# A change to a kernel

A Trainium2 kernel in raw Bass for eight cores. Each change is traced through the code before it is run; then its result is given, and at the end why.

## The inputs

From the reference program:

~~~python
D_MODEL = 2048
BATCH = 16
SEQ = 256
DEPTH = 1
DEC_BATCH = 4
DEC_SEQ = 2048
PAST_LEN = 256
GRID_W = 64
ATT_HEAD_DIM = 64
V_HEAD_DIM = 2 * ATT_HEAD_DIM
ATT_WIDTH = D_MODEL // 2
N_ATT_HEADS = ATT_WIDTH // V_HEAD_DIM
QK_WIDTH = N_ATT_HEADS * 2 * ATT_HEAD_DIM
SGU_WIDTH = D_MODEL // 2
SGU_GROUP_DIM = 128
N_SGU_GROUPS = SGU_WIDTH // SGU_GROUP_DIM
CHUNK = 128
MIX_WIDTH = ATT_WIDTH + SGU_WIDTH
IN_WIDTH = 2 * QK_WIDTH + ATT_WIDTH + 2 * SGU_WIDTH
D_FF = 4 * D_MODEL
Q_BLOCK = 128
ROPE_BASE = 10000.0
EPS = 1e-6
kernel_name = "hybrid_diffattn_sgu_dit_step"
def setup_inputs(seed: int = 0) -> dict:
    key = jax.random.key(seed)
    ks = jax.random.split(key, 24)
    f32 = jnp.float32
    nrm = lambda k, s, sc: jax.random.normal(k, s, f32) * sc
    L, D = DEPTH, D_MODEL
    return {
        "x_prompt": nrm(ks[0], (BATCH, SEQ, D), 1.0),
        "x_sample": nrm(ks[1], (DEC_BATCH, DEC_SEQ, D), 1.0),
        "cache_k": nrm(ks[2], (DEC_BATCH, L, PAST_LEN, N_ATT_HEADS, 2, ATT_HEAD_DIM), 1.0),
        "cache_v": nrm(ks[3], (DEC_BATCH, L, PAST_LEN, N_ATT_HEADS, V_HEAD_DIM), 1.0),
        "c": nrm(ks[4], (DEC_BATCH, D), 1.0),
        "c_ctx": nrm(ks[5], (D,), 1.0),
        "w_ada": nrm(ks[6], (L, D, 6 * D), 0.5 * D ** -0.5),
        "b_ada": nrm(ks[7], (L, 6 * D), 0.02),
        "norm1_w": 1.0 + nrm(ks[8], (L, D), 0.02),
        "norm2_w": 1.0 + nrm(ks[9], (L, D), 0.02),
        "w_in": nrm(ks[10], (L, D, IN_WIDTH), D ** -0.5),
        "q_norm_w": 1.0 + nrm(ks[11], (L, ATT_HEAD_DIM), 0.02),
        "k_norm_w": 1.0 + nrm(ks[12], (L, ATT_HEAD_DIM), 0.02),
        "lambda_q1": nrm(ks[13], (L, ATT_HEAD_DIM), 0.1),
        "lambda_k1": nrm(ks[14], (L, ATT_HEAD_DIM), 0.1),
        "lambda_q2": nrm(ks[15], (L, ATT_HEAD_DIM), 0.1),
        "lambda_k2": nrm(ks[16], (L, ATT_HEAD_DIM), 0.1),
        "subln_w": 1.0 + nrm(ks[17], (L, V_HEAD_DIM), 0.02),
        "sgu_norm_w": 1.0 + nrm(ks[18], (L, SGU_WIDTH), 0.02),
        "w_s": nrm(ks[19], (L, N_SGU_GROUPS, CHUNK, CHUNK), CHUNK ** -0.5),
        "b_s": 1.0 + nrm(ks[20], (L, N_SGU_GROUPS, CHUNK), 0.01),
        "w_o": nrm(ks[21], (L, MIX_WIDTH, D), MIX_WIDTH ** -0.5),
        "w_ff1": nrm(ks[22], (L, D, D_FF), D ** -0.5),
        "w_ff2": nrm(ks[23], (L, D_FF, D), D_FF ** -0.5),
    }
~~~

## The kernel

This version passes the check below. Parts that the changes do not touch are left out, as marked.

~~~python
import math
from contextlib import ExitStack
import numpy as np
import concourse.bass as bass
import concourse.mybir as mybir
from concourse.bass_utils import run_bass_kernel_spmd
F32 = mybir.dt.float32
BF16 = mybir.dt.bfloat16
AF = mybir.ActivationFunctionType
ALU = mybir.AluOpType
D = 2048
NCORES = 8
EPS = 1e-6
LAM_INIT = 0.8 - 0.6 * math.exp(-0.3 * 0)
NTOK = 1536
NALL = 2560
NKEY = 2816
HALF = 768
class _Node:
    __slots__ = ("eng", "signal", "dma")
class Sched:
    def __init__(self, nc, es):
# ... lines 23 to 25 left out
        self.esem = {e: es.enter_context(nc.semaphore("c_" + e)) for e in self.eng}
# ... lines 27 to 32 left out
    def _wait(self, eng, sem_name, sem, val):
        if self.waited[eng].get(sem_name, 0) >= val:
            return
        self.eng[eng].wait_ge(sem, val)
        self.waited[eng][sem_name] = val
    def add(self, eng, fn, reads=(), writes=(), key=None):
# ... lines 39 to 53 left out
        ins = fn(self.eng[eng])
# ... lines 55 to 57 left out
        if key is not None:
            name = "d_" + str(key)
            if name not in self.dsem:
                self.dsem[name] = self.es.enter_context(self.nc.semaphore(name))
# ... lines 62 to 75 left out
    def fence(self):
        out = []
        for f in self.eng:
            if self.cnt[f] > 0:
                nd = _Node()
                nd.eng, nd.dma, nd.signal = f, False, ("c_" + f, self.esem[f], self.cnt[f])
                out.append(nd)
        for name, sem in self.dsem.items():
            nd = _Node()
            nd.eng, nd.dma, nd.signal = "sp", True, (name, sem, 16 * self.dcnt[name])
            out.append(nd)
        return out
    def nodes(self, keys):
        out = {}
        for k in keys:
            w = self.last_w.get(k)
            if w is not None:
                out[id(w)] = w
            for nd in self.readers.get(k, ()):
                out[id(nd)] = nd
        return list(out.values())
    def seed(self, keys, nodes):
        for k in keys:
            self.readers[k] = list(nodes)
    def barrier(self, engines=("pe", "act", "dve", "pool", "sp")):
        for e in engines:
            for f in self.eng:
                if self.cnt[f] > 0:
                    self._wait(e, "c_" + f, self.esem[f], self.cnt[f])
            for name, sem in self.dsem.items():
                self._wait(e, name, sem, 16 * self.dcnt[name])
        self.last_w = {}
        self.readers = {}
class Bump:
    def __init__(self, t, off, end):
        self.t, self.off, self.end = t, off, end
    def take(self, n, dt=BF16):
        w = n * (2 if dt == F32 else 1)
        assert self.off + w <= self.end, (self.off, w, self.end)
        ap = self.t[:, self.off:self.off + w]
        self.off += w
        return ap.bitcast(F32) if dt == F32 else ap
class Ring:
    def __init__(self, name, tiles):
        self.name = name
        self.tiles = tiles
        self.i = 0
    def next(self):
        j = self.i % len(self.tiles)
        self.i += 1
        return self.tiles[j], (self.name, j)
def build_program():
    nc = bass.Bass("TRN2", target_bir_lowering=False)
    def din(name, shape):
        return nc.dram_tensor(name, list(shape), F32, kind="ExternalInput").ap()
    def dout(name, shape):
        return nc.dram_tensor(name, list(shape), F32, kind="ExternalOutput").ap()
# ... lines 133 to 143 left out
    gsc = nc.dram_tensor("gate_rows", [4, D], F32)
    def flat(t):
        return t.rearrange("p k n -> p (k n)")
    def xrows(tt):
        if tt < 4:
            return xp[tt * 128:(tt + 1) * 128, :]
        return xs[(tt - 4) * 128:(tt - 3) * 128, :]
    def yrows(tt):
        if tt < 4:
            return yp[tt * 128:(tt + 1) * 128, :]
        return ys[(tt - 4) * 128:(tt - 3) * 128, :]
    top = ExitStack()
    _body(nc, top, locals())
    return nc
def _body(nc, top, L):
    globals().update({k: v for k, v in L.items() if k not in ("nc", "top")})
    with top:
        S = Sched(nc, top)
        A = S.add
        def sbt(es, name, shape, dt=F32):
            return es.enter_context(nc.sbuf_tensor(name, list(shape), dt))
        def pst(es, name, shape, dt=F32):
            return es.enter_context(nc.psum_tensor(name, list(shape), dt))
        pg = Ring("pg", [pst(top, "pg%d" % i, [128, 512]) for i in range(2)])
        pS = Ring("pS", [pst(top, "pS%d" % i, [128, 512]) for i in range(2)])
        pO = [pst(top, "pO%d" % i, [128, 512]) for i in range(2)]
        pTf = [pst(top, "pT%d" % i, [128, 512]) for i in range(2)]
        pTb = [t[:].bitcast(BF16) for t in pTf]
        pT = Ring("pT", pTb)
        p6_tiles = [pg.tiles[0], pg.tiles[1], pS.tiles[0], pS.tiles[1], pO[0], pO[1]]
        p6_names = [("pg", 0), ("pg", 1), ("pS", 0), ("pS", 1), ("pO", 0), ("pO", 1)]
        p6_i = [0]
        def p6_next():
            j = p6_i[0] % 6
            p6_i[0] += 1
            return p6_tiles[j], p6_names[j]
        identb = sbt(top, "identb", [128, 128], BF16)
        identf = sbt(top, "identf", [128, 128])
        bones = sbt(top, "bones", [128, 128], BF16)
        perm = sbt(top, "perm", [128, 128], BF16)
        epsc = sbt(top, "epsc", [128, 1])
        A1 = sbt(top, "A1", [128, 16, 2]); S1 = sbt(top, "S1", [128, 16, 2])
        A2 = sbt(top, "A2", [128, 16, 2]); S2 = sbt(top, "S2", [128, 16, 2])
        scT = sbt(top, "scT", [128, 16, 2], BF16)
        nw2_t = sbt(top, "nw2_t", [128, 16])
        attT = sbt(top, "attT", [128, 8, NTOK], BF16)
        shr = sbt(top, "shr", [128, 16384], BF16)
        def sguT_ap(g, c0, n):
            return shr[:, g * NTOK + c0:g * NTOK + c0 + n]
        qkw_t = sbt(top, "qkw_t", [128, 2])
        neglam = sbt(top, "neglam", [128, 1])
        subw = sbt(top, "subw", [128, 128])
        st_a = Ring("st_a", [sbt(top, "st_a%d" % i, [128, 8]) for i in range(4)])
        st_b = Ring("st_b", [sbt(top, "st_b%d" % i, [128, 8]) for i in range(4)])
        A("pool", lambda e: e.dma_start(out=identb[:], in_=c_ident), writes=["identb"], key="identb")
        A("sp", lambda e: e.dma_start(out=identf[:], in_=c_ident), writes=["identf"], key="identf")
# ... lines 200 to 206 left out
        with ExitStack() as p0:
            lam_t = sbt(p0, "lam_t", [128, 256]); lam_p = sbt(p0, "lam_p", [128, 128]); lam_s = sbt(p0, "lam_s", [128, 4])
            A("sp", lambda e: e.dma_start(out=lam_t[:], in_=lamv), writes=["lam_t"], key="lam_t")
            for j in range(2):
# ... lines 211 to 213 left out
                A("dve", lambda e, j=j: e.reduce_sum(out=lam_s[:, j:j + 1], in_=lam_p[:, j * 64:(j + 1) * 64], axis=mybir.AxisListType.X),
                  reads=[("lam_p", j)], writes=[("lam_s", j)])
                A("act", lambda e, j=j: e.activation(out=lam_s[:, 2 + j:3 + j], in_=lam_s[:, j:j + 1], func=AF.Exp),
                  reads=[("lam_s", j)], writes=[("lam_e", j)])
            A("dve", lambda e: e.tensor_tensor(out=neglam[:], in0=lam_s[:, 3:4], in1=lam_s[:, 2:3], op=ALU.subtract),
# ... lines 219 to 234 left out
                def mm(e, wt=wt, pt=pt):
                    for kc in range(16):
                        ins = e.matmul(pt[0:2, :], lhsT=scT[:, kc, :], rhs=wt[:, kc, :], start=(kc == 0), stop=(kc == 15))
                    return ins
# ... lines 239 to 244 left out
                def tr(e, pt=pt, chunk=chunk):
                    for kc in range(16):
                        c0 = chunk * D + kc * 128
                        ins = e.transpose(pt[:, kc * 2:kc * 2 + 2], mod[0:2, c0:c0 + 128], identf[0:2, 0:2])
                    return ins
# ... lines 250 to 256 left out
        MODC = [("modc", i) for i in range(2)]
# ... lines 258 to 267 left out
        def norm_tr(xn, xnr, Acol, Scol, r, dst, dst_res, col0):
            for q in range(2):
                pt, pr = pT.next()
                def tr(e, pt=pt, q=q):
                    for j in range(8):
                        kc = q * 8 + j
                        ins = e.transpose(pt[:, j * 128:(j + 1) * 128], xn[:, kc * 128:(kc + 1) * 128], identb[:])
                    return ins
                A("pe", tr, reads=[xnr, "identb"], writes=[pr])
                for j in range(8):
                    kc = q * 8 + j
                    if q == 0:
                        A("act", lambda e, pt=pt, j=j, kc=kc: e.activation(out=dst(kc, col0, 128), in_=pt[:, j * 128:(j + 1) * 128], func=AF.Identity,
                                                                          bias=Scol[:, kc, r:r + 1], scale=Acol[:, kc, r:r + 1]),
                          reads=[pr] + MODC, writes=[(dst_res, kc)])
                    else:
                        A("dve", lambda e, pt=pt, j=j, kc=kc: e.tensor_scalar(out=dst(kc, col0, 128), in0=pt[:, j * 128:(j + 1) * 128],
                                                                             scalar1=Acol[:, kc, r:r + 1], scalar2=Scol[:, kc, r:r + 1],
                                                                             op0=ALU.mult, op1=ALU.add),
                          reads=[pr] + MODC, writes=[(dst_res, kc)])
        with ExitStack() as pf:
            hT_own = sbt(pf, "hT_own", [128, 16, NTOK], BF16)
            def hTs(kc, c0, n):
                if c0 < NTOK:
                    return hT_own[:, kc, c0:c0 + n]
                return shr[:, kc * 1024 + (c0 - NTOK):kc * 1024 + (c0 - NTOK) + n]
            with ExitStack() as pn:
                xt_ring = Ring("xt", [sbt(pn, "xt%d" % i, [128, D]) for i in range(2)])
                xn_ring = Ring("xn", [sbt(pn, "xn%d" % i, [128, D], BF16) for i in range(2)])
                prev = None
                for tt in range(20):
# ... lines 299 to 301 left out
                    if prev is not None:
                        norm_tr(prev[0], prev[1], A1, S1, 0 if prev[2] < 4 else 1, hTs, ("hT", prev[2]), prev[2] * 128)
                    prev = cur
                norm_tr(prev[0], prev[1], A1, S1, 1, hTs, ("hT", prev[2]), prev[2] * 128)
                S.barrier()
            ARENA = 50700
            arena = sbt(pf, "arena", [128, ARENA], BF16)
            if True:
                ar = Bump(arena, 0, ARENA)
                def tk3(a_, b_, dt=BF16):
                    return ar.take(a_ * b_, dt).rearrange("p (a b) -> p a b", b=b_)
                wsm = Ring("wsm", [tk3(16, 128) for i in range(5)])
                W_END = ar.off
                cosT = ar.take(2048); sinT = ar.take(2048)
                A("pool", lambda e: e.dma_start(out=cosT[:], in_=c_cos), writes=["cosT"], key="cosT")
                A("pool", lambda e: e.dma_start(out=sinT[:], in_=c_sin), writes=["sinT"], key="sinT")
                qz = [tk3(2, NTOK) for p in range(2)]
                kT = [ar.take(NKEY) for p in range(2)]
                vv = [tk3(22, 130) for p in range(2)]
                ckb = Ring("ckb", [tk3(2, 128) for i in range(2)])
                wa2 = Ring("wa2", [tk3(16, 128) for i in range(2)])
                mch = Ring("mch", [ar.take(128, F32)[0:2, :] for i in range(2)])
                badaT_t = ar.take(64, F32)
                tf = Ring("tf", [ar.take(512, F32) for i in range(4)])
                tb_ring = Ring("tbf", [ar.take(512) for i in range(4)])
                PT_ring = Ring("PT", [ar.take(512) for i in range(4)])
                o_raw = [tk3(4, 130, F32) for c in range(2)]
                a0_b = [tk3(2, 128, F32) for b in range(2)]
                o_b = [tk3(2, 128, F32) for b in range(2)]
                on_b = [tk3(2, 128) for b in range(2)]
                A("sp", lambda e: e.dma_start(out=badaT_t[:], in_=badaT), writes=["badaT_t"], key="badaT_t")
                for p in range(2):
                    A("dve", lambda e, p=p: e.memset(qz[p][64:128, 0, :], 0.0), writes=[("qpad", p, 0)])
                    A("dve", lambda e, p=p: e.memset(qz[p][0:64, 1, :], 0.0), writes=[("qpad", p, 1)])
                    A("dve", lambda e, p=p: e.memset(vv[p][:, :, 128:130], 1.0), writes=[("vones", p)])
                s_ring = Ring("pS", [pS.tiles[0], pS.tiles[1]])
                pj_tiles = [pg.tiles[0], pg.tiles[1], pTf[1]]
                pj_names = [("pg", 0), ("pg", 1), ("pT", 1)]
                pj_i = [0]
                pm, pmb, pmr = pTf[0], pTb[0], ("pT", 0)
                def pj_next():
                    j = pj_i[0] % 3
                    pj_i[0] += 1
                    return pj_tiles[j], pj_names[j]
                class Posts:
                    def __init__(self):
                        self.t = 0
                        self.q = []
                        self.n = 0
                    def post(self, delay, fn):
                        self.q.append((self.t + delay, self.n, fn))
                        self.n += 1
                    def tick(self):
                        self.t += 1
                        while True:
                            due = [x for x in self.q if x[0] <= self.t]
                            if not due:
                                return
                            x = min(due)
                            self.q.remove(x)
                            x[2]()
                    def flush(self):
                        while self.q:
                            self.tick()
                FP = Posts()
                MP = Posts()
                pm_held = [None]
                def pm_free():
                    fn, pm_held[0] = pm_held[0], None
                    if fn is not None:
                        fn()
                def pm_use(emit, consume):
                    pm_free()
                    emit()
                    pm_held[0] = consume
                    FP.post(1, lambda: pm_free() if pm_held[0] is consume else None)
                wslab = {}
                def w_dma(h, kind):
                    wt, wr = wsm.next()
                    row = {"q": 0, "k": 8, "v": 16}[kind] + h
                    A("pool", lambda e: e.dma_start(out=flat(wt[:]), in_=w_in[row, :, :]), writes=[wr], key=wr)
                    wslab[(h, kind)] = (wt, wr)
                def c_dma(h):
                    kt, kr = ckb.next()
                    A("pool", lambda e: e.dma_start(out=kt[:], in_=ck[:, h * 128:(h + 1) * 128].rearrange("(t p) n -> p t n", p=128)), writes=[kr], key=kr)
                    wslab[(h, "c")] = (kt, kr)
                ada_slots = {}
                ada_i = [0]
                def ada_dma(k):
                    wt, wr = wa2.next()
                    A("pool", lambda e: e.dma_start(out=flat(wt[:]), in_=w_adaB[k, :, :]), writes=[wr], key=wr)
                    ada_slots[k] = (wt, wr)
                def ada_unit():
                    k = ada_i[0]
                    if k >= 64:
                        return
                    ada_i[0] += 1
                    ci, j = k // 16, k % 16
                    wt, wr = ada_slots.pop(k)
                    if ci < 2:
                        dst = S2 if ci == 0 else A2
                        def mm(e):
                            for kc in range(16):
                                ins = e.matmul(pm[:, 0:2], lhsT=wt[:, kc, :], rhs=scT[:, kc, :], start=(kc == 0), stop=(kc == 15))
                            return ins
                        pm_use(lambda: A("pe", mm, reads=[wr, "scT"], writes=[pmr]),
                               lambda: A("dve", lambda e: e.tensor_tensor(out=dst[:, j, :], in0=pm[:, 0:2], in1=badaT_t[:, ci * 32 + 2 * j:ci * 32 + 2 * j + 2], op=ALU.add),
                                         reads=[pmr, "badaT_t"], writes=[("modc2", ci, j)]))
                        if k == 31:
                            def fin():
                                for r in range(2):
                                    A("dve", lambda e, r=r: e.scalar_tensor_tensor(out=A2[:, :, r], in0=A2[:, :, r], scalar=1.0, in1=nw2_t[:], op0=ALU.add, op1=ALU.mult),
                                      reads=[("modc2", 1, jj) for jj in range(16)] + ["nw2_t"], writes=[("modc2", 1, jj) for jj in range(16)])
                            FP.post(2, fin)
                    else:
                        gi = ci - 2
                        mt, mr = mch.next()
                        A("sp", lambda e: e.dma_start(out=mt[:], in_=badaG[gi, :, j * 128:(j + 1) * 128]), writes=[mr], key=mr)
                        def mm(e):
                            for kc in range(16):
                                ins = e.matmul(pm[0:2, 0:128], lhsT=scT[:, kc, :], rhs=wt[:, kc, :], start=(kc == 0), stop=(kc == 15))
                            return ins
                        def fin():
                            A("dve", lambda e: e.tensor_tensor(out=mt[:], in0=pm[0:2, 0:128], in1=mt[:], op=ALU.add), reads=[pmr, mr], writes=[mr])
                            A("sp", lambda e: e.dma_start(out=gsc[2 * gi:2 * gi + 2, j * 128:(j + 1) * 128], in_=mt[:]), reads=[mr], writes=[("gsc", gi, j)], key=("gsc", k % 2))
                        pm_use(lambda: A("pe", mm, reads=[wr, "scT"], writes=[pmr]), fin)
                    if k + 2 < 64:
                        FP.post(2, lambda: ada_dma(k + 2))
                def blk_chain(h, kind, tb, pt, pr):
                    p = h % 2
                    wcol = 0 if kind == "q" else 1
                    c0 = tb * 512
                    st = {}
                    def c1():
                        sq, sqr = tb_ring.next()
                        A("act", lambda e: e.activation(out=sq[:], in_=pt[:], func=AF.Square), reads=[pr], writes=[sqr])
                        st["sq"] = (sq, sqr)
                    def c2():
                        sq, sqr = st["sq"]
                        pm_use(lambda: A("pe", lambda e: e.matmul(pm[:], lhsT=bones[:], rhs=sq[:], start=True, stop=True), reads=[sqr, "bones"], writes=[pmr]), c3)
                    def c3():
                        rs, rsr = tf.next()
                        A("act", lambda e: e.activation(out=rs[:], in_=pm[:], func=AF.Ln, bias=epsc[:, 0:1], scale=1.0), reads=[pmr, "epsc"], writes=[rsr])
                        A("act", lambda e: e.activation(out=rs[:], in_=rs[:], func=AF.Exp, scale=-0.5), reads=[rsr], writes=[rsr])
                        st["rs"] = (rs, rsr)
                    def c4():
                        rs, rsr = st["rs"]
                        zt, zr = tf.next() if tb == 0 else tb_ring.next()
                        A("dve", lambda e: e.scalar_tensor_tensor(out=zt[:], in0=pt[:], scalar=qkw_t[:, wcol:wcol + 1], in1=rs[:], op0=ALU.mult, op1=ALU.mult),
                          reads=[pr, rsr, "qkw"], writes=[zr])
                        st["z"] = (zt, zr)
                    def c5():
                        zt, zr = st["z"]
                        if tb == 0:
                            if kind == "q":
                                for c in range(2):
                                    A("act", lambda e, c=c: e.activation(out=qz[p][64 * c:64 * c + 64, c, 0:512], in_=zt[64 * c:64 * c + 64, :], func=AF.Copy),
                                      reads=[zr], writes=[("q", p, c, 0)])
                            else:
                                A("dve", lambda e: e.tensor_copy(out=kT[p][:, 0:512], in_=zt[:]), reads=[zr], writes=[("kT", p, 0)])
                                def tr(e):
                                    for j in range(4):
                                        ins = e.transpose(pm[:, j * 128:(j + 1) * 128], zt[:, j * 128:(j + 1) * 128], identf[:])
                                    return ins
                                pm_use(lambda: A("pe", tr, reads=[zr, "identf"], writes=[pmr]), c7)
                            return
                        A("pe", lambda e: e.matmul(pt[:], lhsT=perm[:], rhs=zt[:], start=True, stop=True), reads=[zr, "perm"], writes=[pr])
                        t1, t1r = tf.next()
                        r0 = (tb - 1) * 512
                        A("pool", lambda e: e.tensor_tensor(out=t1[:], in0=zt[:], in1=cosT[:, r0:r0 + 512], op=ALU.mult), reads=[zr, "cosT"], writes=[t1r])
                        st["t1"] = (t1, t1r)
                    def c7():
                        so, sor = tf.next()
                        A("act", lambda e: e.activation(out=so[:], in_=pm[:], func=AF.Copy), reads=[pmr], writes=[sor])
                        A("sp", lambda e: e.dma_start(out=sk[:, h * 128:(h + 1) * 128].rearrange("(t p) n -> p t n", p=128), in_=so[:].rearrange("p (t n) -> p t n", n=128)),
                          reads=[sor], key=sor)
                    def c6():
                        if tb == 0:
                            return
                        t1, t1r = st["t1"]
                        t2, t2r = tf.next()
                        r0 = (tb - 1) * 512
                        A("dve", lambda e: e.tensor_tensor(out=t2[:], in0=pt[:], in1=sinT[:, r0:r0 + 512], op=ALU.mult), reads=[pr, "sinT"], writes=[t2r])
                        if kind == "k":
                            A("dve", lambda e: e.tensor_tensor(out=kT[p][:, c0:c0 + 512], in0=t1[:], in1=t2[:], op=ALU.add), reads=[t1r, t2r], writes=[("kT", p, tb)])
                        else:
                            for c in range(2):
                                A("dve", lambda e, c=c: e.tensor_tensor(out=qz[p][64 * c:64 * c + 64, c, c0:c0 + 512], in0=t1[64 * c:64 * c + 64, :], in1=t2[64 * c:64 * c + 64, :],
                                                                        op=ALU.add), reads=[t1r, t2r], writes=[("q", p, c, tb)])
                    for d, fn in ((1, c1), (2, c2), (4, c4), (5, c5), (6, c6)):
                        FP.post(d, fn)
                def fill(h):
                    p = h % 2
                    def tick():
                        FP.tick()
                    def blk(kind, tb):
                        wt, wr = wslab[(h, kind)]
                        pt, pr = pj_next()
                        for u in range(4):
                            tick()
                            def mm(e, u=u):
                                for kc in range(4 * u, 4 * u + 4):
                                    ins = e.matmul(pt[:], lhsT=wt[:, kc, :], rhs=hTs(kc, tb * 512, 512), start=(kc == 0), stop=(kc == 15))
                                return ins
                            A("pe", mm, reads=[wr] + [("hT", tb * 4 + j) for j in range(4)], writes=[pr])
                            if u == 3:
                                blk_chain(h, kind, tb, pt, pr)
                            yield
                    def vgrp(tb):
                        wt, wr = wslab[(h, "v")]
                        pt, pr = pj_next()
                        for u in range(4):
                            tick()
                            def mm(e, u=u):
                                for kc in range(16):
                                    ins = e.matmul(pt[:, u * 128:(u + 1) * 128], lhsT=hTs(kc, tb * 512 + u * 128, 128), rhs=wt[:, kc, :], start=(kc == 0), stop=(kc == 15))
                                return ins
                            A("pe", mm, reads=[wr] + [("hT", tb * 4 + u)], writes=[pr])
                            if u == 3:
                                def ev():
                                    A("act", lambda e: e.activation(out=vv[p][:, tb * 4:tb * 4 + 4, 0:128], in_=pt[:].rearrange("p (t n) -> p t n", n=128), func=AF.Copy),
                                      reads=[pr], writes=[("vv", p, tb)])
                                    if tb == 0:
                                        so, sor = tf.next()
                                        A("act", lambda e: e.activation(out=so[:], in_=pt[:], func=AF.Copy), reads=[pr], writes=[sor])
                                        A("sp", lambda e: e.dma_start(out=sv[:, h * 128:(h + 1) * 128].rearrange("(t p) n -> p t n", p=128), in_=so[:].rearrange("p (t n) -> p t n", n=128)),
                                          reads=[sor], key=sor)
                                FP.post(1, ev)
                            yield
                    def cache():
                        tick()
                        kt, kr = wslab[(h, "c")]
                        def tr(e):
                            for j in range(2):
                                ins = e.transpose(pmb[:, j * 128:(j + 1) * 128], kt[:, j, :], identb[:])
                            return ins
                        pm_use(lambda: A("pe", tr, reads=[kr, "identb"], writes=[pmr]),
                               lambda: A("dve", lambda e: e.tensor_copy(out=kT[p][:, NALL:NKEY], in_=pmb[:, 0:256]), reads=[pmr], writes=[("kT", p, 5)]))
                        yield
                    def ada(n):
                        if h == 0:
                            return
                        for _ in range(n):
                            tick()
                            ada_unit()
                            yield
                    A("pool", lambda e: e.dma_start(out=vv[p][:, 20:22, 0:128], in_=cv[:, h * 128:(h + 1) * 128].rearrange("(t p) n -> p t n", p=128)),
                      writes=[("vv", p, 5)], key=("cvv", p))
                    yield from blk("k", 1)
                    yield from ada(1)
# ... lines 552 to 566 left out
                    yield from ada(1)
                    yield from vgrp(3)
                    yield from blk("k", 3)
                    yield from ada(1)
                    yield from vgrp(4)
                    yield from blk("k", 4)
                    if h + 1 < 8:
                        FP.post(3, lambda: w_dma(h + 1, "v"))
                    yield from ada(1)
                    yield from blk("q", 0)
                    yield from ada(1)
                    FP.flush()
                FILL_UNITS = 4 * 13 + 1 + 8
                LATK = list(range(4, 22))
                BLOCKS = [(512, LATK), (768, LATK), (0, [0, 1]), (1024, LATK), (256, [2, 3]), (1280, LATK)]
                steps = [(h, q0, kt, ki, len(keys)) for h in range(8) for (q0, keys) in BLOCKS for ki, kt in enumerate(keys)]
                fills = {h: fill(h) for h in range(8)}
                filled = [0] * 9
                def pull(h):
                    if h >= 8 or filled[h] < 0:
                        return False
                    try:
                        next(fills[h])
                        filled[h] += 1
                        return True
                    except StopIteration:
                        filled[h] = -1
                        return False
                def drain(h):
                    while pull(h):
                        pass
                s_of = {}
                def s_mm(si):
                    if si >= len(steps):
                        return
                    h, q0, kt, ki, n = steps[si]
                    if filled[h] >= 0:
                        drain(h)
                    p = h % 2
                    ps_, psr = s_ring.next()
                    A("pe", lambda e: e.matmul(ps_[:], lhsT=kT[p][:, kt * 128:(kt + 1) * 128], rhs=qz[p][:, :, q0:q0 + 256], start=True, stop=True),
                      reads=[("kT", p, kt // 4)] + [x for c in range(2) for x in (("qpad", p, c), ("q", p, c, q0 // 512))], writes=[psr])
                    s_of[si] = (ps_, psr)
                pO_res = [("pO", 0), ("pO", 1)]
                fin_i = [0]
                fin_busy = [False, False]
                def finish(h, q0):
                    z = fin_i[0] % 2
                    fin_i[0] += 1
                    if fin_busy[z]:
                        MP.flush()
                    fin_busy[z] = True
                    sb_, sbr = st_b.next()
                    sc_, scr = st_a.next()
                    orw, a0_t, o_t, on_t = o_raw[z], a0_b[z], o_b[z], on_b[z]
                    for b in range(2):
                        A("dve", lambda e, b=b: e.tensor_copy(out=orw[:, 2 * b:2 * b + 2, 0:129], in_=pO[b][:, 0:260].rearrange("p (a b) -> p a b", b=130)[:, :, 0:129]),
                          reads=[pO_res[b]], writes=[("oraw", z, b)])
                    ORAW = [("oraw", z, b) for b in range(2)]
                    def f1():
                        A("dve", lambda e: e.reciprocal(out=sb_[:, 0:4], in_=orw[:, :, 128]), reads=ORAW, writes=[sbr])
                        odd = sb_[:, 0:4].rearrange("p (a b) -> p a b", b=2)[:, :, 1]
                        A("dve", lambda e: e.tensor_scalar(out=odd, in0=odd, scalar1=neglam[:, 0:1], scalar2=None, op0=ALU.mult),
                          reads=[sbr, "neglam"], writes=[sbr])
                    def f2():
                        for b in range(2):
                            A("dve", lambda e, b=b: e.tensor_scalar(out=a0_t[:, b, :], in0=orw[:, 2 * b, 0:128], scalar1=sb_[:, 2 * b:2 * b + 1], scalar2=None, op0=ALU.mult),
                              reads=ORAW + [sbr], writes=[("a0", z, b)])
                        for b in range(2):
                            A("dve", lambda e, b=b: e.scalar_tensor_tensor(out=o_t[:, b, :], in0=orw[:, 2 * b + 1, 0:128], scalar=sb_[:, 2 * b + 1:2 * b + 2], in1=a0_t[:, b, :],
                                                                           op0=ALU.mult, op1=ALU.add),
                              reads=ORAW + [sbr, ("a0", z, b)], writes=[("o_t", z, b)])
                    def f3():
                        A("dve", lambda e: e.tensor_tensor(out=a0_t, in0=o_t, in1=o_t, op=ALU.mult),
                          reads=[("o_t", z, b) for b in range(2)], writes=[("a0", z, b) for b in range(2)])
                        A("dve", lambda e: e.reduce_sum(out=sc_[:, 0:2], in_=a0_t, axis=mybir.AxisListType.X), reads=[("a0", z, b) for b in range(2)], writes=[scr])
                    def f4():
                        A("act", lambda e: e.activation(out=sc_[:, 4:6], in_=sc_[:, 0:2], func=AF.Ln, bias=epsc[:, 0:1], scale=1.0 / 128), reads=[scr, "epsc"], writes=[scr])
                        A("act", lambda e: e.activation(out=sc_[:, 4:6], in_=sc_[:, 4:6], func=AF.Exp, scale=-0.5), reads=[scr], writes=[scr])
                    def f5():
                        for b in range(2):
                            A("dve", lambda e, b=b: e.scalar_tensor_tensor(out=on_t[:, b, :], in0=o_t[:, b, :], scalar=sc_[:, 4 + b:5 + b], in1=subw[:], op0=ALU.mult, op1=ALU.mult),
                              reads=[("o_t", z, b), scr, "subw"], writes=[("on_t", z, b)])
                    def f6():
                        def tr(e):
                            for b in range(2):
                                ins = e.transpose(pmb[:, b * 128:(b + 1) * 128], on_t[:, b, :], identb[:])
                            return ins
                        A("pe", tr, reads=[("on_t", z, b) for b in range(2)] + ["identb"], writes=[pmr])
                    def f7():
                        A("dve", lambda e: e.tensor_copy(out=attT[:, h, q0:q0 + 256], in_=pmb[:, 0:256]), reads=[pmr], writes=[("attT", h, q0)])
                    def f8():
                        fin_busy[z] = False
                        pm_use(f6, f7)
                    for d, fn in ((1, f1), (2, f2), (3, f3), (4, f4), (6, f5), (8, f8)):
                        MP.post(d, fn)
                for kd in ("k", "q", "v"):
                    w_dma(0, kd)
                c_dma(0)
                ada_dma(0)
                ada_dma(1)
                drain(0)
                s_mm(0)
                s_mm(1)
                NS = len(steps) // 8
                for si, (h, q0, kt, ki, n) in enumerate(steps):
                    p = h % 2
                    MP.tick()
                    ps_, psr = s_of.pop(si)
                    P, Pr = PT_ring.next()
                    A("act", lambda e, ps_=ps_, P=P: e.activation(out=P[:], in_=ps_[:], func=AF.Exp, scale=0.125), reads=[psr], writes=[Pr])
                    want = ((si % NS) + 1) * FILL_UNITS // (NS - 3)
                    if h + 1 < 8 and ki == 0:
                        want = max(want, filled[h + 1] + 1)
                    while h + 1 < 8 and 0 <= filled[h + 1] < want:
                        if not pull(h + 1):
                            break
                    if h == 7:
                        FP.tick()
                        if si % 8 == 3:
                            ada_unit()
                    s_mm(si + 2)
                    for b in range(2):
                        def av(e, P=P, b=b, kt=kt, ki=ki, p=p, n=n):
                            for c in range(2):
                                ins = e.matmul(pO[b][:, c * 130:c * 130 + 129], lhsT=P[:, c * 256 + b * 128:c * 256 + b * 128 + 128], rhs=vv[p][:, kt, 0:129],
                                               start=(ki == 0 and c == 0), stop=(ki == n - 1), skip_group_check=True)
                            return ins
                        A("pe", av, reads=[Pr, ("vones", p), ("vv", p, kt // 4)], writes=[pO_res[b]])
                    if ki == n - 1:
                        finish(h, q0)
                MP.flush()
                FP.flush()
                while ada_i[0] < 64:
                    ada_unit()
                    FP.flush()
            MODC2 = [("modc2", ci, j) for ci in range(2) for j in range(16)]
            f1 = S.fence()
            tl = Bump(arena, W_END, ARENA)
            wbt = [tl.take(4096) for _ in range(2)]
            R2 = tl.off
            wg = [tl.take(4096) for _ in range(4)]
            gg_ring = Ring("gg", [tl.take(1024, F32) for _ in range(2)])
            gn_ring = Ring("gn", [tl.take(1024) for _ in range(3)])
            sgw = tl.take(1024, F32)
            wsb = tl.take(1024)
            bsb = tl.take(1024, F32)
            mt_ring = Ring("mt", [tl.take(512, F32) for _ in range(3)])
            S.seed([("wg", i) for i in range(4)] + [("gg", i) for i in range(2)] + [("gn", i) for i in range(3)] + ["sgw", "wsb", "bsb"]
                   + [("mt", i) for i in range(3)] + [("wb", 0), ("wb", 1)], f1)
            wb = Ring("wb", [wbt[0], wbt[1], shr[:, 12288:16384]])
            def wcol(wt, kc, c0, n):
                return wt[:, kc * 256 + c0:kc * 256 + c0 + n]
            pend_w = []
            def w_load(src):
                wt, wr = wb.next()
                A("pool", lambda e: e.dma_start(out=wt, in_=src), writes=[wr], key=wr)
                pend_w.append((wt, wr))
            w_order = []
            for half in range(2):
# ... lines 727 to 730 left out
            def w_more():
                if w_pos[0] < len(w_order):
                    w_load(w_order[w_pos[0]])
                    w_pos[0] += 1
            hT_oth = [("hT", t) for t in range(12, 20)]
            S.seed([("sguT", q, tt) for q in range(2) for tt in range(12)] + [("wb", 2)], S.nodes(hT_oth))
            sg3 = shr[:, 0:12288].rearrange("p (g t) -> p g t", t=NTOK)
            def u_dma(gi):
                wt, wr = wsm.next()
                A("pool", lambda e: e.dma_start(out=flat(wt), in_=w_in[24 + gi, :, :]), writes=[wr], key=wr)
                return wt, wr
# ... lines 742 to 747 left out
            for gi in range(8):
                wu, wur = us[gi]
                for tb in range(3):
                    pt, pr = p6_next()
                    def mm(e, pt=pt, wu=wu, tb=tb):
                        for kc in range(16):
                            ins = e.matmul(pt[:], lhsT=wu[:, kc, :], rhs=hTs(kc, tb * 512, 512), start=(kc == 0), stop=(kc == 15))
                        return ins
                    A("pe", mm, reads=[wur] + [("hT", tb * 4 + j) for j in range(4)], writes=[pr])
# ... lines 757 to 776 left out
                    def mm(e, pt=pt, nb=nb):
                        for kc in range(16):
                            ins = e.matmul(pt[:], lhsT=hTs(kc, tt * 128, 128), rhs=wgv[:, 2 * nb:2 * nb + 2, kc, :], start=(kc == 0), stop=(kc == 15))
                        return ins
# ... lines 781 to 784 left out
                def post():
                    A("dve", lambda e: e.tensor_tensor(out=sa[:, 3:4], in0=sa[:, 0:1], in1=sa[:, 1:2], op=ALU.add), reads=[sar], writes=[sar])
                    A("dve", lambda e: e.tensor_scalar(out=sa[:, 3:4], in0=sa[:, 3:4], scalar1=1.0 / 1024, scalar2=None, op0=ALU.mult), reads=[sar], writes=[sar])
                    A("dve", lambda e: e.tensor_tensor(out=sa[:, 4:5], in0=sa[:, 3:4], in1=sa[:, 3:4], op=ALU.mult), reads=[sar], writes=[sar])
                    A("dve", lambda e: e.scalar_tensor_tensor(out=sa[:, 5:6], in0=sa[:, 2:3], scalar=1.0 / 1024, in1=sa[:, 4:5], op0=ALU.mult, op1=ALU.subtract),
                      reads=[sar], writes=[sar])
                    A("act", lambda e: e.activation(out=sa[:, 6:7], in_=sa[:, 5:6], func=AF.Sqrt, bias=epsc[:, 0:1], scale=1.0), reads=[sar, "epsc"], writes=[sar])
                    A("dve", lambda e: e.reciprocal(out=sa[:, 6:7], in_=sa[:, 6:7]), reads=[sar], writes=[sar])
                    A("dve", lambda e: e.tensor_scalar(out=gg, in0=gg, scalar1=sa[:, 3:4], scalar2=sa[:, 6:7], op0=ALU.subtract, op1=ALU.mult), reads=[ggr, sar], writes=[ggr])
                    A("dve", lambda e: e.tensor_tensor(out=gn, in0=gg, in1=sgw, op=ALU.mult), reads=[ggr, "sgw"], writes=[gnr])
# ... lines 795 to 797 left out
                        def mx(e, pm_=pm_, q=q):
                            for j in range(4):
                                g = q * 4 + j
                                ins = e.matmul(pm_[:, j * 128:(j + 1) * 128], lhsT=gn[:, g * 128:(g + 1) * 128], rhs=wsb[:, g * 128:(g + 1) * 128], start=True, stop=True)
                            return ins
# ... lines 803 to 829 left out
            def ytile(half, nb):
                c = slice(nb * 256, nb * 256 + 256)
                if half == 0:
                    return [(yp[:, c], 0, 4), (ys[0:256, c], 4, 2)]
                return [(ys[256:1024, c], 0, 6)]
            def xtile(nb):
                return xs[256:1024, nb * 256:nb * 256 + 256]
            def rows(ap):
                return ap.rearrange("(t p) n -> p t n", p=128)
# ... lines 839 to 843 left out
            def fused_add(pt, pr, ti, nb, gi, r):
                tmp, tmr = tmp_ring.next()
                c = slice(nb * 256, nb * 256 + 256)
                A("dve", lambda e: e.tensor_tensor(out=tmp, in0=pt[:, 0:256], in1=gates[gi * 2 + r][:, c], op=ALU.mult), reads=[pr, ("gates", gi * 2 + r)], writes=[tmr])
                A("dve", lambda e: e.tensor_tensor(out=acc[:, ti, c], in0=acc[:, ti, c], in1=tmp, op=ALU.add), reads=[tmr, ("acc", ti, nb)], writes=[("acc", ti, nb)])
            for half in range(2):
# ... lines 850 to 856 left out
                        def mm(e, pt=pt, wt=wt, tt=tt):
                            for kc in range(16):
                                lt = attT[:, kc, tt * 128:(tt + 1) * 128] if kc < 8 else sguT_ap(kc - 8, tt * 128, 128)
                                ins = e.matmul(pt[:, 0:256], lhsT=lt, rhs=wcol(wt, kc, 0, 256), start=(kc == 0), stop=(kc == 15))
                            return ins
# ... lines 862 to 884 left out
                        def tr(e, pt=pt, q=q):
                            for j in range(8):
                                kc = q * 8 + j
                                ins = e.transpose(pt[:, j * 128:(j + 1) * 128], xn[:, kc * 128:(kc + 1) * 128], identb[:])
                            return ins
# ... lines 890 to 918 left out
                for rd in range(4):
                    for fb in range(8):
                        wt, wr = pend_w.pop(0)
                        for (fj, c0, cn) in ((0, 0, 512), (1, 0, 512), (0, 512, 256), (1, 512, 256)):
                            fc = fb * 2 + fj
                            pt, pr = p6_next()
                            def mm(e, pt=pt, wt=wt, fj=fj, c0=c0, cn=cn):
                                for kc in range(16):
                                    ins = e.matmul(pt[:, 0:cn], lhsT=wcol(wt, kc, fj * 128, 128), rhs=h2T[:, kc, c0:c0 + cn], start=(kc == 0), stop=(kc == 15))
                                return ins
# ... lines 929 to 940 left out
                            def mm(e, pt=pt, wt=wt, ti=ti):
                                for fc in range(16):
                                    ins = e.matmul(pt[:, 0:256], lhsT=aT[:, fc, ti * 128:(ti + 1) * 128], rhs=wcol(wt, fc, 0, 256), start=(fc == 0), stop=(fc == 15))
                                return ins
# ... lines 945 to 956 left out
def _rope_tables(order):
    n_freq = 16
    freqs = (10000.0 ** (-np.arange(n_freq, dtype=np.float32) / n_freq)).astype(np.float32)
    r = (order // 64).astype(np.float32)
    col = (order % 64).astype(np.float32)
    ang_r = r[:, None] * freqs
    ang_c = col[:, None] * freqs
    ang = np.concatenate([ang_r, ang_r, ang_c, ang_c], axis=-1)
    cos = np.cos(ang).astype(np.float32).T
    sin = np.sin(ang).astype(np.float32).T
    return np.ascontiguousarray(np.concatenate([cos, cos], 0)), np.ascontiguousarray(np.concatenate([sin, sin], 0))
# ... lines 968 to 979 left out
_NC_CACHE = {}
def kernel(x_prompt, x_sample, cache_k, cache_v, c, c_ctx, w_ada, b_ada, norm1_w, norm2_w, w_in,
# ... lines 982 to 987 left out
    def slabs(w, n):
        k, c = w.shape
        return np.ascontiguousarray(w.reshape(16, 128, c // n, n).transpose(2, 1, 0, 3).reshape(c // n, 128, 16 * n))
    wa_, wi_, w2_, ba_ = f(w_ada)[0], f(w_in)[0], f(w_ff2)[0], f(b_ada)[0]
    shared = {
# ... lines 993 to 996 left out
        "qkw": np.ascontiguousarray(np.stack([np.tile(f(q_norm_w)[0], 2), np.tile(f(k_norm_w)[0], 2)], axis=1)),
# ... lines 998 to 1040 left out
~~~

## The check

Each version is built for the chip and then run in the instruction-level simulator with its race detector on. The run must end, and the outputs must be finite and agree with the reference within bounds. A version can fail by a data race, a semaphore race, a deadlock, NaN or inf, wrong values, a read of memory that it has not written, or a refusal by the build. The simulator fills memory that was never written with NaN and refuses most reads of bytes that still belong to an earlier tile.

## Change 1, to the kernel above

~~~diff
--- before.py
+++ after.py
@@ -165,7 +165,8 @@
         def pst(es, name, shape, dt=F32):
             return es.enter_context(nc.psum_tensor(name, list(shape), dt))
         pg = Ring("pg", [pst(top, "pg%d" % i, [128, 512]) for i in range(2)])
-        pS = Ring("pS", [pst(top, "pS%d" % i, [128, 512]) for i in range(2)])
+        pSS = pst(top, "pSS", [128, 1024])
+        pS = Ring("pS", [pSS[:, i * 512:(i + 1) * 512] for i in range(2)])
         pO = [pst(top, "pO%d" % i, [128, 512]) for i in range(2)]
         pTf = [pst(top, "pT%d" % i, [128, 512]) for i in range(2)]
         pTb = [t[:].bitcast(BF16) for t in pTf]
@@ -315,7 +316,7 @@
                 cosT = ar.take(2048); sinT = ar.take(2048)
                 A("pool", lambda e: e.dma_start(out=cosT[:], in_=c_cos), writes=["cosT"], key="cosT")
                 A("pool", lambda e: e.dma_start(out=sinT[:], in_=c_sin), writes=["sinT"], key="sinT")
-                qz = [tk3(2, NTOK) for p in range(2)]
+                qz = [ar.take(NTOK) for p in range(2)]
                 kT = [ar.take(NKEY) for p in range(2)]
                 vv = [tk3(22, 130) for p in range(2)]
                 ckb = Ring("ckb", [tk3(2, 128) for i in range(2)])
@@ -331,10 +332,8 @@
                 on_b = [tk3(2, 128) for b in range(2)]
                 A("sp", lambda e: e.dma_start(out=badaT_t[:], in_=badaT), writes=["badaT_t"], key="badaT_t")
                 for p in range(2):
-                    A("dve", lambda e, p=p: e.memset(qz[p][64:128, 0, :], 0.0), writes=[("qpad", p, 0)])
-                    A("dve", lambda e, p=p: e.memset(qz[p][0:64, 1, :], 0.0), writes=[("qpad", p, 1)])
                     A("dve", lambda e, p=p: e.memset(vv[p][:, :, 128:130], 1.0), writes=[("vones", p)])
-                s_ring = Ring("pS", [pS.tiles[0], pS.tiles[1]])
+                s_ring = Ring("pSh", [pSS[:].rearrange("p (c n) -> p c n", c=2)[:, :, i * 256:(i + 1) * 256] for i in range(2)])
                 pj_tiles = [pg.tiles[0], pg.tiles[1], pTf[1]]
                 pj_names = [("pg", 0), ("pg", 1), ("pT", 1)]
                 pj_i = [0]
@@ -454,9 +453,7 @@
                         zt, zr = st["z"]
                         if tb == 0:
                             if kind == "q":
-                                for c in range(2):
-                                    A("act", lambda e, c=c: e.activation(out=qz[p][64 * c:64 * c + 64, c, 0:512], in_=zt[64 * c:64 * c + 64, :], func=AF.Copy),
-                                      reads=[zr], writes=[("q", p, c, 0)])
+                                A("act", lambda e: e.activation(out=qz[p][:, 0:512], in_=zt[:], func=AF.Copy), reads=[zr], writes=[("q", p, 0)])
                             else:
                                 A("dve", lambda e: e.tensor_copy(out=kT[p][:, 0:512], in_=zt[:]), reads=[zr], writes=[("kT", p, 0)])
                                 def tr(e):
@@ -485,9 +482,7 @@
                         if kind == "k":
                             A("dve", lambda e: e.tensor_tensor(out=kT[p][:, c0:c0 + 512], in0=t1[:], in1=t2[:], op=ALU.add), reads=[t1r, t2r], writes=[("kT", p, tb)])
                         else:
-                            for c in range(2):
-                                A("dve", lambda e, c=c: e.tensor_tensor(out=qz[p][64 * c:64 * c + 64, c, c0:c0 + 512], in0=t1[64 * c:64 * c + 64, :], in1=t2[64 * c:64 * c + 64, :],
-                                                                        op=ALU.add), reads=[t1r, t2r], writes=[("q", p, c, tb)])
+                            A("dve", lambda e: e.tensor_tensor(out=qz[p][:, c0:c0 + 512], in0=t1[:], in1=t2[:], op=ALU.add), reads=[t1r, t2r], writes=[("q", p, tb)])
                     for d, fn in ((1, c1), (2, c2), (4, c4), (5, c5), (6, c6)):
                         FP.post(d, fn)
                 def fill(h):
@@ -604,8 +599,11 @@
                         drain(h)
                     p = h % 2
                     ps_, psr = s_ring.next()
-                    A("pe", lambda e: e.matmul(ps_[:], lhsT=kT[p][:, kt * 128:(kt + 1) * 128], rhs=qz[p][:, :, q0:q0 + 256], start=True, stop=True),
-                      reads=[("kT", p, kt // 4)] + [x for c in range(2) for x in (("qpad", p, c), ("q", p, c, q0 // 512))], writes=[psr])
+                    def fn(e):
+                        for c in range(2):
+                            ins = e.matmul(ps_[:, c, :], lhsT=kT[p][64 * c:64 * c + 64, kt * 128:(kt + 1) * 128], rhs=qz[p][64 * c:64 * c + 64, q0:q0 + 256], start=True, stop=True)
+                        return ins
+                    A("pe", fn, reads=[("kT", p, kt // 4), ("q", p, q0 // 512)], writes=[psr])
                     s_of[si] = (ps_, psr)
                 pO_res = [("pO", 0), ("pO", 1)]
                 fin_i = [0]
@@ -674,7 +672,7 @@
                     MP.tick()
                     ps_, psr = s_of.pop(si)
                     P, Pr = PT_ring.next()
-                    A("act", lambda e, ps_=ps_, P=P: e.activation(out=P[:], in_=ps_[:], func=AF.Exp, scale=0.125), reads=[psr], writes=[Pr])
+                    A("act", lambda e, ps_=ps_, P=P: e.activation(out=P.rearrange("p (c n) -> p c n", c=2), in_=ps_, func=AF.Exp, scale=0.125), reads=[psr], writes=[Pr])
                     want = ((si % NS) + 1) * FILL_UNITS // (NS - 3)
                     if h + 1 < 8 and ki == 0:
                         want = max(want, filled[h + 1] + 1)
@@ -700,6 +698,7 @@
                 while ada_i[0] < 64:
                     ada_unit()
                     FP.flush()
+            S.seed([("pS", i) for i in range(2)], S.nodes([("pSh", i) for i in range(2)]))
             MODC2 = [("modc2", ci, j) for ci in range(2) for j in range(16)]
             f1 = S.fence()
             tl = Bump(arena, W_END, ARENA)
~~~

### Trace

1. Hunks, in order.
- a. `pS0`, `pS1` become one PSUM tensor `pSS` [128, 1024] fp32; ring `pS` holds its two 512-column halves.
- b. `qz[p]` shrinks from [128, 2, 1536] to [128, 1536] bf16; later arena offsets drop by 3072.
- c. The `qpad` memsets go. `s_ring` is renamed `pSh`; slot i is `pSS` viewed as (c, n), columns `i*256:(i+1)*256` of both halves.
- d. `c5`, q, tb 0: one ACT copy over 128 partitions, key `("q", p, 0)`.
- e. `c6`, q: one DVE add, key `("q", p, tb)`.
- f. `s_mm`: two K=64 matmuls into `ps_[:, c, :]`, reads `("kT", p, kt//4)` and `("q", p, q0//512)`.
- g. The Exp reads the 3-D `ps_` and writes `P` viewed as (c, n).
- h. After attention, `("pS", i)` is seeded with the nodes of `("pSh", i)`.

2. Space (a, b). `pSS` is 1024 × 4 B = 4 KiB per partition, two banks, as before. The count is pg 2 + pSS 2 + pO 2 + pT 2 = 8 banks. `pSS` follows two 2 KiB tensors, so it starts on a bank edge: columns 0:512 are bank X, 512:1024 bank Y. The arena only shrinks in the attention part, and `W_END` is fixed before `qz`, so the `tl` layout is the same.

3. Values (c, f, g). Before, `rhs=qz[p][:, :, q0:q0 + 256]` with zero padding gave columns 0:256 = contraction over partitions 0:64 and 256:512 = contraction over 64:128. Now c=0 contracts `kT[p][0:64]` with `qz[p][0:64]`, c=1 contracts 64:128 with 64:128. The sums are the same. The Exp writes `P` columns `c*256 + n`, and `av` reads `P[:, c * 256 + b * 128:c * 256 + b * 128 + 128]`, which matches. Each output is 256 fp32 columns in one bank with `start=True, stop=True`; a start clears the bits of the whole bank, not data, and nothing in `pSS` accumulates during attention. The arithmetic holds.

4. Are all `qz` bytes written before being read (c, d, e)? `q0` runs over 512, 768, 0, 1024, 256, 1280, so `q0 // 512` is 1, 1, 0, 2, 0, 2. `c5` writes columns 0:512 on all partitions under `("q", p, 0)`; `c6` writes `c0:c0 + 512` under `("q", p, tb)`. Writer and reader keys agree. `blk("q", 0)` is printed; the calls for tb 1 and 2 lie in the part of `fill` that is left out. `s_mm` runs `drain(h)` first and `fill` ends in `FP.flush()`, so the writes are issued before the reads. No padding is read any more, and the removed memsets carried only the `qpad` waits.

5. Operand legality (f, g). `lhsT` and `rhs` both start at partition 64c with K=64; the output starts at PSUM partition 0 with M=128. The Trainium skill, "TensorE: Matmul & The Clock Gate", allows tile positions at 0/32/64/96 that match the operands' start partitions. The ACT input has steps 512 and 1 inside a 1024-column row, all along the partition. Both are legal forms.

6. Do the two row tiles of one `fn` share a bank? c=0 writes `pSS` columns `i*256..` in bank X, c=1 writes `512 + i*256..` in bank Y. For slot 0 these are 0:256 and 512:768; for slot 1, 256:512 and 768:1024. Row tile 0 always goes to X and row tile 64 always to Y, so the row-tile rule is kept, also between consecutive `s_mm` calls.

7. Do the two ring slots share banks? By step 6, slot 0 and slot 1 each occupy half of X and half of Y, on all four quadrants. The keys are `("pSh", 0)` and `("pSh", 1)`, so the scheduler sees them as separate resources. Before the change each slot was a whole bank of its own.

8. The loop by hand. Prologue: `s_mm(0)` → slot 0, `s_mm(1)` → slot 1, both on PE.
- si=0: Exp(0) has `reads=[psr]` = `("pSh", 0)`, `writes=[Pr]` = `("PT", 0)`. It waits on the PE count of `s_mm(0)` only. `s_mm(1)` is the next PE work and has a later count; it needs `("kT", 0, 1)` and `("q", 0, 1)`, the same keys as `s_mm(0)` (kt 4 and 5, q0 512), so it starts directly behind. ACT then reads X[0:256], Y[0:256] while PE writes X[256:512], Y[256:512], with no semaphore between them.
- Then `s_mm(2)` → slot 0 waits for Exp(0) as reader. `av(0)` waits for Exp(0).
- si=1: Exp(1) reads slot 1 and waits for `s_mm(1)`; `("PT", 1)` is fresh. `s_mm(2)` waits for Exp(0) only, so at the end of Exp(0) both Exp(1) and `s_mm(2)` are released. Again a read and a write of X and Y have no order.
- A middle trip, si=41: Exp(41) reads slot 1, waits for `s_mm(41)` and for `av(37)` as last reader of `("PT", 1)`. PE order is ... `av(37)`, ..., `s_mm(41)`, `av(39)`, `s_mm(42)`. Both waits lie before `s_mm(42)`, which writes slot 0 after Exp(40).
- Last trips: there are 8 × 76 = 608 steps; Exp(606) is unordered with `s_mm(607)`; `s_mm(608)` returns early, so only Exp(607) is free of it.

9. Could another wait close the gap? `_wait` keeps per-engine high marks, so an ACT wait on a later PE count would cover it. On si=0 no ACT instruction is issued between `s_mm(1)` and Exp(0): `MP.tick()` has an empty queue. The body of `add` is partly left out; the printed `reads`/`writes` give it no common key for the pair. The Trainium skill, "PSUM — Partial Sum Buffer", states that a TensorE write and a ScalarE read on one bank × quadrant collide even at disjoint columns, and that guarding must go by bank, not by address. The pair is a bank conflict that no line orders.

10. The seed (h). Later phases use `p6_next` with `("pS", 0)` = X and `("pS", 1)` = Y. Both get the last writers and readers of both `pSh` keys as readers, so the first later write waits for Exp(606) and Exp(607). That hand-over is closed. Any earlier use of `pS` would precede `S.barrier()`; those lines are partly left out.

11. Deadlock? Each wait points to an instruction issued earlier in program order; the ring depth of two and the `s_mm(si + 2)` lead are unchanged, so no cycle forms.

12. Weighing. Values, initialisation, space and operands close in steps 2 to 6 and 10. The one fault is the unordered ACT read and PE write on banks X and Y, present from si=0 and on every trip but the last, independent of data. Byte ranges are disjoint, so a pass would need bank conflicts to go unnoticed, yet the check counts them as races. The forecast is a data race by PSUM bank conflict between Exp(0) and `s_mm(1)`.

Verdict before the run: it fails with a data race (chance of passing: 12 in 100).

### Result

The version failed with a data race.

~~~text
PsumBankConflict: PSUM bank conflict (core 0): Activation READ(pSS) and the earlier PE WRITE(pSS) both use PSUM bank 2, partitions 0-31, and nothing orders them: the earlier instruction is PE instruction #951 and engine Activation is only synchronized with PE instructions through #950.
Prior Instruction I-2383 :  PE Matmult out=[dt.float32@pSS_set+256:[[1024, 128], [1, 256]]] in=[dt.bfloat16@arena_set+14848:[[50700, 64], [1, 256]], dt.bfloat16@arena_set+18048:[[50700, 64], [1, 128]]] start_tensor_calc=True stop_tensor_calc=True tile_size=(64, 128) tile_position=(0, 0) 
Current Instruction I-2386 : ACT Activation out=[dt.bfloat16@arena_set+40152:[[50700, 128], [1, 512]]] in=[dt.float32@pSS_set:[[1024, 128], [512, 2], [1, 256]], 0, 0.125, 0] func=ActivationFunctionType.Exp  update:S[c_act]++1
~~~

## Trying a fix

Step 8 already found this fault: PE #951 is c=0 of `s_mm(1)` (`pSS` columns 256:512), unordered with Exp(0) reading `pSS` from column 0 in bank 2; Activation holds PE only through #950, the end of `s_mm(0)`. Both slots need one common bank key.

~~~diff
--- before.py
+++ after.py
@@ -604,5 +604,5 @@
                             ins = e.matmul(ps_[:, c, :], lhsT=kT[p][64 * c:64 * c + 64, kt * 128:(kt + 1) * 128], rhs=qz[p][64 * c:64 * c + 64, q0:q0 + 256], start=True, stop=True)
                         return ins
-                    A("pe", fn, reads=[("kT", p, kt // 4), ("q", p, q0 // 512)], writes=[psr])
+                    A("pe", fn, reads=[("kT", p, kt // 4), ("q", p, q0 // 512)], writes=[psr, "pSS"])
                     s_of[si] = (ps_, psr)
                 pO_res = [("pO", 0), ("pO", 1)]
@@ -673,5 +673,5 @@
                     ps_, psr = s_of.pop(si)
                     P, Pr = PT_ring.next()
-                    A("act", lambda e, ps_=ps_, P=P: e.activation(out=P.rearrange("p (c n) -> p c n", c=2), in_=ps_, func=AF.Exp, scale=0.125), reads=[psr], writes=[Pr])
+                    A("act", lambda e, ps_=ps_, P=P: e.activation(out=P.rearrange("p (c n) -> p c n", c=2), in_=ps_, func=AF.Exp, scale=0.125), reads=[psr, "pSS"], writes=[Pr])
                     want = ((si % NS) + 1) * FILL_UNITS // (NS - 3)
                     if h + 1 < 8 and ki == 0:
~~~

With the key `"pSS"`, Exp(0) waits for its last writer `s_mm(1)`, `s_mm(2)` waits for Exp(0), and Exp(1) waits for `s_mm(2)`; the alternation continues. Every wait points backwards in issue order, so no cycle forms. Space and the row tiles' separate banks stay unchanged, and the seed still reaches Exp(607). The remaining risk is likely handling of two written keys in the left-out body of `add`, or a hidden second fault; both look small. Chance of passing: 90 in 100.

The patched version passed the check.

The run confirms the diagnosis and passes steps 4 and 10 to the end in the simulator; the patched version was not run on a chip. The patch cures the fault: `"pSS"` orders exactly the pairs that share banks. It gives up the overlap of Exp(si) with `s_mm(si + 1)`, and keeps the smaller `qz` and the two K=64 row tiles. The forecast's doubt about two written keys did not come true.

## Why change 1 failed

The Trainium skill, "PSUM — Partial Sum Buffer", gives the rule: a TensorE write and a ScalarE read on one bank × quadrant collide even at disjoint columns, so order must go by bank. In the original kernel each slot of the ring was a whole bank, so its own key guarded all of it.

On a chip the skill gives `PSUM_COLLISION` and wrong read data when the accesses overlap (not run).

The trace in hindsight. Steps 7 and 8 decided it and hold. Step 9 rested on the partly left-out `add`; the message settles it, since no other wait had closed the gap. Step 2's bank alignment is confirmed by bank 2, step 5's operands by the build. Steps 4 and 10 rested on left-out lines of `fill` and of the early phases; the first run stopped before testing them fully, and the patched version, which keeps the same `qz` layout, keys and seed, passed.

To carry over. When a change re-slices PSUM ring slots, map each slot to its banks: if two slots have separate dependency keys and share a bank × quadrant, those keys do not order the accesses of two engines to it (here a PE write and an ACT read), even at disjoint columns; unless another wait orders them, they conflict.
